# Software-pipelining the q/kv LoRA norm loop on the vector engine, plus removal of unused semaphores and helper parameters

A Trainium2 kernel in raw Bass, reviewed for correctness before it was run.

## The reference

~~~python
import jax, jax.numpy as jnp
from jax import lax
import numpy as np
D_MODEL = 1024
BATCH = 1
SEQ = 512
DEPTH = 1
CHUNK = 64
LEFT_CHUNKS = 8
BAND = (LEFT_CHUNKS + 1) * CHUNK
N_HEADS = 8
HEAD_DIM = 64
D_ATTN = N_HEADS * HEAD_DIM
D_CONV = 512
CONV_K = 31
MAX_REL = 128
D_FF = 2816
FFN_CONV_K = 3
EPS = 1e-6
NEG_INF = -1e30
IN_WIDTHS = (D_ATTN, D_ATTN, D_ATTN, D_CONV, D_CONV, D_MODEL, D_MODEL)
D_IN = D_ATTN * 3 + D_CONV * 2 + D_MODEL * 2
def rms_norm(x, g):
    xf = x.astype(jnp.float32)
    y = xf * lax.rsqrt(jnp.mean(xf * xf, axis=-1, keepdims=True) + EPS)
    return (y * g.astype(jnp.float32)).astype(x.dtype)
def layer_norm(x, g, b):
    xf = x.astype(jnp.float32)
    mu = jnp.mean(xf, axis=-1, keepdims=True)
    var = jnp.mean(jnp.square(xf - mu), axis=-1, keepdims=True)
    y = (xf - mu) * lax.rsqrt(var + EPS)
    return (y * g.astype(jnp.float32) + b.astype(jnp.float32)).astype(x.dtype)
def causal_dwconv(x, w, b):
    k = w.shape[0]
    y = lax.conv_general_dilated(
        x, w[:, None, :].astype(x.dtype), window_strides=(1,), padding=[(k - 1, 0)],
        dimension_numbers=('NWC', 'WIO', 'NWC'), feature_group_count=x.shape[-1])
    return y + b
def chunk_band(t):
    b, s, h, dh = t.shape
    nc = s // CHUNK
    tc = t.reshape(b, nc, CHUNK, h, dh)
    tp = jnp.pad(tc, ((0, 0), (LEFT_CHUNKS, 0), (0, 0), (0, 0), (0, 0)))
    band = jnp.stack([tp[:, j:j + nc] for j in range(LEFT_CHUNKS + 1)], axis=2)
    return band.reshape(b, nc, BAND, h, dh)
def chunked_rel_attention(q, k, v, rel_bias):
    b, s, _ = q.shape
    nc = s // CHUNK
    qc = q.reshape(b, nc, CHUNK, N_HEADS, HEAD_DIM)
    kb = chunk_band(k.reshape(b, s, N_HEADS, HEAD_DIM))
    vb = chunk_band(v.reshape(b, s, N_HEADS, HEAD_DIM))
    scores = jnp.einsum('bcqhd,bckhd->bhcqk', qc, kb).astype(jnp.float32) * (HEAD_DIM ** -0.5)
    qi = jnp.arange(CHUNK)
    kj = jnp.arange(BAND)
    rel = LEFT_CHUNKS * CHUNK + qi[:, None] - kj[None, :]
    idx = jnp.clip(rel, -MAX_REL, MAX_REL) + MAX_REL
    bias = rel_bias[:, idx].astype(jnp.float32)
    scores = scores + bias[None, :, None, :, :]
    key_chunk = jnp.arange(nc)[:, None] - LEFT_CHUNKS + (kj // CHUNK)[None, :]
    valid = key_chunk >= 0
    scores = jnp.where(valid[None, None, :, None, :], scores, NEG_INF)
    probs = jax.nn.softmax(scores, axis=-1).astype(v.dtype)
    out = jnp.einsum('bhcqk,bckhd->bcqhd', probs, vb)
    return out.reshape(b, s, D_ATTN)
def token_mixer(h, w_in, b_in, rel_bias, w_attn_o, w_dw, b_dw, g_ln, b_ln,
                w_conv_o, b_conv_o, w_mix_o):
    z = h @ w_in + b_in
    splits = list(np.cumsum(IN_WIDTHS)[:-1])
    q, k, v, glu_a, glu_b, gate_a, gate_b = jnp.split(z, splits, axis=-1)
    a = chunked_rel_attention(q, k, v, rel_bias) @ w_attn_o
    u = glu_a * jax.nn.sigmoid(glu_b)
    u = causal_dwconv(u, w_dw, b_dw)
    u = jax.nn.silu(layer_norm(u, g_ln, b_ln))
    cb = u @ w_conv_o + b_conv_o
    y = jax.nn.sigmoid(gate_a) * a + jax.nn.sigmoid(gate_b) * cb
    return y @ w_mix_o
def conv_ffn(h, w_up, w_dw, b_dw, w_down):
    u = causal_dwconv(h @ w_up, w_dw, b_dw)
    val, gt = jnp.split(u, 2, axis=-1)
    return (jax.nn.gelu(gt) * val) @ w_down
def first_inputs(seed: int = 0) -> dict:
    key = jax.random.key(seed)
    ks = jax.random.split(key, 26)
    L = DEPTH
    def nrm(k, shape, scale):
        return jax.random.normal(k, shape, jnp.float32) * scale
    def gain(k, shape):
        return 1.0 + 0.1 * jax.random.normal(k, shape, jnp.float32)
    return {
        "x": nrm(ks[0], (BATCH, SEQ, D_MODEL), 1.0),
        "c": nrm(ks[1], (BATCH, D_MODEL), 1.0),
        "w_ada": nrm(ks[2], (L, D_MODEL, 6 * D_MODEL), 0.5 * D_MODEL ** -0.5),
        "b_ada": nrm(ks[3], (L, 6 * D_MODEL), 0.01),
        "g_pre_mix": gain(ks[4], (L, D_MODEL)),
        "g_post_mix": gain(ks[5], (L, D_MODEL)),
        "w_in": nrm(ks[6], (L, D_MODEL, D_IN), D_MODEL ** -0.5),
        "b_in": nrm(ks[7], (L, D_IN), 0.01),
        "rel_bias": nrm(ks[8], (L, N_HEADS, 2 * MAX_REL + 1), 0.5),
        "w_attn_o": nrm(ks[9], (L, D_ATTN, D_MODEL), D_ATTN ** -0.5),
        "w_dw_conv": nrm(ks[10], (L, CONV_K, D_CONV), CONV_K ** -0.5),
        "b_dw_conv": nrm(ks[11], (L, D_CONV), 0.01),
        "g_conv_ln": gain(ks[12], (L, D_CONV)),
        "b_conv_ln": nrm(ks[13], (L, D_CONV), 0.01),
        "w_conv_o": nrm(ks[14], (L, D_CONV, D_MODEL), D_CONV ** -0.5),
        "b_conv_o": nrm(ks[15], (L, D_MODEL), 0.01),
        "w_mix_o": nrm(ks[16], (L, D_MODEL, D_MODEL), D_MODEL ** -0.5),
        "g_pre_ffn": gain(ks[17], (L, D_MODEL)),
        "g_post_ffn": gain(ks[18], (L, D_MODEL)),
        "w_up": nrm(ks[19], (L, D_MODEL, 2 * D_FF), D_MODEL ** -0.5),
        "w_dw_ffn": nrm(ks[20], (L, FFN_CONV_K, 2 * D_FF), FFN_CONV_K ** -0.5),
        "b_dw_ffn": nrm(ks[21], (L, 2 * D_FF), 0.01),
        "w_down": nrm(ks[22], (L, D_FF, D_MODEL), D_FF ** -0.5),
    }
def first_block(x, c, w_ada, b_ada, g_pre_mix, g_post_mix, w_in, b_in, rel_bias,
              w_attn_o, w_dw_conv, b_dw_conv, g_conv_ln, b_conv_ln, w_conv_o,
              b_conv_o, w_mix_o, g_pre_ffn, g_post_ffn, w_up, w_dw_ffn, b_dw_ffn,
              w_down):
    c_act = jax.nn.silu(c)
    for l in range(DEPTH):
        mod = c_act @ w_ada[l] + b_ada[l]
        sh_m, sc_m, gt_m, sh_f, sc_f, gt_f = [m[:, None, :] for m in jnp.split(mod, 6, axis=-1)]
        h = rms_norm(x, g_pre_mix[l]) * (1.0 + sc_m) + sh_m
        y = token_mixer(h, w_in[l], b_in[l], rel_bias[l], w_attn_o[l], w_dw_conv[l],
                        b_dw_conv[l], g_conv_ln[l], b_conv_ln[l], w_conv_o[l],
                        b_conv_o[l], w_mix_o[l])
        x = x + gt_m * rms_norm(y, g_post_mix[l])
        h = rms_norm(x, g_pre_ffn[l]) * (1.0 + sc_f) + sh_f
        y = conv_ffn(h, w_up[l], w_dw_ffn[l], b_dw_ffn[l], w_down[l])
        x = x + gt_f * rms_norm(y, g_post_ffn[l])
    return x
DEPTH_2 = 2
N_MIXERS = 2
PLE_DIM = 256
NEG_BIG = -1e30
A_HEADS = 16
A_KV_HEADS = 4
A_GROUP = A_HEADS // A_KV_HEADS
A_HEAD_DIM = D_MODEL // A_HEADS
A_WIDTH = A_HEADS * A_HEAD_DIM
A_KV_WIDTH = A_KV_HEADS * A_HEAD_DIM
A_IN = A_WIDTH + 2 * A_KV_WIDTH + A_WIDTH
WINDOW = 128
BLOCK = 128
B_HEADS = 16
B_NOPE = 64
B_ROPE = 32
B_VDIM = 64
B_WIDTH = B_HEADS * B_VDIM
Q_LORA = 384
KV_LORA = 256
B_IN = Q_LORA + KV_LORA + B_ROPE + B_WIDTH
ROPE_THETA = 10000.0
Q_BLOCK = 128
N_A = (DEPTH_2 + 1) // 2
N_B = DEPTH_2 // 2
def rms_norm_2(x, g):
    xf = x.astype(jnp.float32)
    y = xf * lax.rsqrt(jnp.mean(xf * xf, axis=-1, keepdims=True) + EPS)
    return (y * g.astype(jnp.float32)).astype(x.dtype)
def alibi_slopes(n):
    return 2.0 ** (-8.0 * jnp.arange(1, n + 1, dtype=jnp.float32) / n)
def rotate(x, cos, sin):
    half = x.shape[-1] // 2
    x1, x2 = x[..., :half], x[..., half:]
    return jnp.concatenate([x1 * cos - x2 * sin, x1 * sin + x2 * cos], axis=-1)
def windowed_gqa(u, w_in, sink, w_out):
    B_, S, _ = u.shape
    nb = S // BLOCK
    proj = u @ w_in
    q, k, v, z = jnp.split(proj, [A_WIDTH, A_WIDTH + A_KV_WIDTH, A_WIDTH + 2 * A_KV_WIDTH], axis=-1)
    q = q.reshape(B_, nb, BLOCK, A_KV_HEADS, A_GROUP, A_HEAD_DIM).swapaxes(0, 1)
    k = k.reshape(B_, S, A_KV_HEADS, A_HEAD_DIM)
    v = v.reshape(B_, S, A_KV_HEADS, A_HEAD_DIM)
    pad = ((0, 0), (BLOCK, BLOCK), (0, 0), (0, 0))
    kp = jnp.pad(k, pad)
    vp = jnp.pad(v, pad)
    scale = A_HEAD_DIM ** -0.5
    slopes = alibi_slopes(A_HEADS).reshape(A_KV_HEADS, A_GROUP)
    sink_l = sink.astype(jnp.float32).reshape(A_KV_HEADS, A_GROUP)
    qi = jnp.arange(BLOCK)
    kj = jnp.arange(3 * BLOCK)
    rel = (kj[None, :] - BLOCK) - qi[:, None]
    dist = jnp.abs(rel).astype(jnp.float32)
    in_window = jnp.abs(rel) <= WINDOW
    def block_fn(args):
        q_blk, b = args
        start = b * BLOCK
        k_blk = lax.dynamic_slice_in_dim(kp, start, 3 * BLOCK, axis=1)
        v_blk = lax.dynamic_slice_in_dim(vp, start, 3 * BLOCK, axis=1)
        s_pos = start - BLOCK + kj
        valid = in_window & ((s_pos >= 0) & (s_pos < S))[None, :]
        logits = jnp.einsum('bqkgd,bskd->bkgqs', q_blk, k_blk).astype(jnp.float32) * scale
        logits = logits - slopes[:, :, None, None] * dist
        logits = jnp.where(valid, logits, NEG_BIG)
        sink_col = jnp.broadcast_to(sink_l[None, :, :, None, None], logits.shape[:-1] + (1,))
        probs = jax.nn.softmax(jnp.concatenate([logits, sink_col], axis=-1), axis=-1)[..., :-1]
        return jnp.einsum('bkgqs,bskd->bqkgd', probs.astype(v_blk.dtype), v_blk)
    o = lax.map(block_fn, (q, jnp.arange(nb)))
    o = o.swapaxes(0, 1).reshape(B_, S, A_WIDTH)
    return (o * jax.nn.silu(z)) @ w_out
def mla(u, w_in, q_norm, w_qb, kv_norm, w_kvb, w_out):
    B_, S, _ = u.shape
    nb = S // Q_BLOCK
    proj = u @ w_in
    cq, ckv, k_rope, z = jnp.split(proj, [Q_LORA, Q_LORA + KV_LORA, Q_LORA + KV_LORA + B_ROPE], axis=-1)
    q = (rms_norm_2(cq, q_norm) @ w_qb).reshape(B_, S, B_HEADS, B_NOPE + B_ROPE)
    q_nope, q_rope = q[..., :B_NOPE], q[..., B_NOPE:]
    kv = (rms_norm_2(ckv, kv_norm) @ w_kvb).reshape(B_, S, B_HEADS, B_NOPE + B_VDIM)
    k_nope, v = kv[..., :B_NOPE], kv[..., B_NOPE:]
    half = B_ROPE // 2
    inv_freq = ROPE_THETA ** (-jnp.arange(half, dtype=jnp.float32) / half)
    ang = jnp.arange(S, dtype=jnp.float32)[:, None] * inv_freq[None, :]
    cos, sin = jnp.cos(ang).astype(u.dtype), jnp.sin(ang).astype(u.dtype)
    q_rope = rotate(q_rope, cos[:, None, :], sin[:, None, :])
    k_rope = rotate(k_rope, cos, sin)
    scale = (B_NOPE + B_ROPE) ** -0.5
    qn = q_nope.reshape(B_, nb, Q_BLOCK, B_HEADS, B_NOPE).swapaxes(0, 1)
    qr = q_rope.reshape(B_, nb, Q_BLOCK, B_HEADS, B_ROPE).swapaxes(0, 1)
    def block_fn(args):
        qn_b, qr_b = args
        logits = (jnp.einsum('bqhd,bshd->bhqs', qn_b, k_nope)
                  + jnp.einsum('bqhr,bsr->bhqs', qr_b, k_rope)).astype(jnp.float32) * scale
        probs = jax.nn.softmax(logits, axis=-1)
        return jnp.einsum('bhqs,bshd->bqhd', probs.astype(v.dtype), v)
    o = lax.map(block_fn, (qn, qr)).swapaxes(0, 1).reshape(B_, S, B_WIDTH)
    return (o * jax.nn.silu(z)) @ w_out
def second_inputs(seed: int = 0) -> dict:
    key = jax.random.key(seed)
    ks = jax.random.split(key, 18)
    f32 = jnp.float32
    nrm = lambda k, shape, s: jax.random.normal(k, shape, f32) * s
    gain = lambda k, shape: 1.0 + 0.05 * jax.random.normal(k, shape, f32)
    return {
        "x": jax.random.normal(ks[0], (BATCH, SEQ, D_MODEL), f32),
        "p": jax.random.normal(ks[1], (DEPTH_2, BATCH, SEQ, PLE_DIM), f32),
        "norm_g": gain(ks[2], (DEPTH_2, D_MODEL)),
        "a_w_in": nrm(ks[3], (N_A, D_MODEL, A_IN), D_MODEL ** -0.5),
        "a_sink": nrm(ks[4], (N_A, A_HEADS), 1.0),
        "a_w_out": nrm(ks[5], (N_A, A_WIDTH, D_MODEL), A_WIDTH ** -0.5),
        "b_w_in": nrm(ks[6], (N_B, D_MODEL, B_IN), D_MODEL ** -0.5),
        "b_q_norm": gain(ks[7], (N_B, Q_LORA)),
        "b_w_qb": nrm(ks[8], (N_B, Q_LORA, B_HEADS * (B_NOPE + B_ROPE)), Q_LORA ** -0.5),
        "b_kv_norm": gain(ks[9], (N_B, KV_LORA)),
        "b_w_kvb": nrm(ks[10], (N_B, KV_LORA, B_HEADS * (B_NOPE + B_VDIM)), KV_LORA ** -0.5),
        "b_w_out": nrm(ks[11], (N_B, B_WIDTH, D_MODEL), B_WIDTH ** -0.5),
        "ple_w": nrm(ks[12], (DEPTH_2, PLE_DIM, D_MODEL), PLE_DIM ** -0.5),
        "ple_norm_g": gain(ks[13], (DEPTH_2, D_MODEL)),
        "ple_w_gate": nrm(ks[14], (DEPTH_2, D_MODEL, D_MODEL), D_MODEL ** -0.5),
        "final_norm_g": gain(ks[15], (D_MODEL,)),
    }
def second_block(x, p, norm_g, a_w_in, a_sink, a_w_out, b_w_in, b_q_norm, b_w_qb,
              b_kv_norm, b_w_kvb, b_w_out, ple_w, ple_norm_g, ple_w_gate, final_norm_g):
    h = x
    for i in range(DEPTH_2):
        u = rms_norm_2(h, norm_g[i])
        j = i // N_MIXERS
        if i % N_MIXERS == 0:
            y = windowed_gqa(u, a_w_in[j], a_sink[j], a_w_out[j])
        else:
            y = mla(u, b_w_in[j], b_q_norm[j], b_w_qb[j], b_kv_norm[j], b_w_kvb[j], b_w_out[j])
        h = h + y
        gate = jax.nn.sigmoid(rms_norm_2(h, ple_norm_g[i]) @ ple_w_gate[i])
        h = h + (p[i] @ ple_w[i]) * gate
    return rms_norm_2(h, final_norm_g)
def setup_inputs(seed=0):
    out = dict(first_inputs(seed))
    for name, value in second_inputs(seed + 1).items():
        if name != "x":
            out[name + "_2"] = value
    return out
def reference(
    x, c, w_ada, b_ada, g_pre_mix, g_post_mix, w_in, b_in, rel_bias, w_attn_o, w_dw_conv,
    b_dw_conv, g_conv_ln, b_conv_ln, w_conv_o, b_conv_o, w_mix_o, g_pre_ffn, g_post_ffn, w_up,
    w_dw_ffn, b_dw_ffn, w_down, p_2, norm_g_2, a_w_in_2, a_sink_2, a_w_out_2, b_w_in_2,
    b_q_norm_2, b_w_qb_2, b_kv_norm_2, b_w_kvb_2, b_w_out_2, ple_w_2, ple_norm_g_2,
    ple_w_gate_2, final_norm_g_2,
):
    x = first_block(
        x, c, w_ada, b_ada, g_pre_mix, g_post_mix, w_in, b_in, rel_bias, w_attn_o, w_dw_conv,
        b_dw_conv, g_conv_ln, b_conv_ln, w_conv_o, b_conv_o, w_mix_o, g_pre_ffn, g_post_ffn,
        w_up, w_dw_ffn, b_dw_ffn, w_down,
    )
    return second_block(
        x, p_2, norm_g_2, a_w_in_2, a_sink_2, a_w_out_2, b_w_in_2, b_q_norm_2, b_w_qb_2,
        b_kv_norm_2, b_w_kvb_2, b_w_out_2, ple_w_2, ple_norm_g_2, ple_w_gate_2, final_norm_g_2,
    )
_drawn_inputs = setup_inputs
def setup_inputs(seed=0):
    import zlib
    import numpy as np
    out = dict(_drawn_inputs(seed))
    spreads = {}
    factors = {'b_ada': 3.992,
     'b_in': 8.0,
     'b_dw_conv': 8.0,
     'b_conv_ln': 8.0,
     'b_conv_o': 8.0,
     'b_dw_ffn': 8.0,
     'norm_g_2': 4.574,
     'a_sink_2': 64.0,
     'b_q_norm_2': 8.0,
     'b_kv_norm_2': 8.0,
     'ple_norm_g_2': 13.875}
    for name, (base, spread) in spreads.items():
        noise = np.random.default_rng([zlib.crc32(name.encode()), seed]).standard_normal(out[name].shape)
        drawn = base * np.exp(spread * noise) if base else spread * noise
        out[name] = __import__('jax').numpy.asarray(drawn.astype(out[name].dtype))
    for name, factor in factors.items():
        out[name] = (out[name] * factor).astype(out[name].dtype)
    return out
~~~

## The kernel before

This version passed the check below.

Parts that the change does not touch are left out, as marked.

~~~python
from contextlib import ExitStack
import numpy as np
import concourse.bass as bass
from concourse import mybir
F32 = mybir.dt.float32
F32R = mybir.dt.float32r
ALU = mybir.AluOpType
ACT = mybir.ActivationFunctionType
AX = mybir.AxisListType
P = 128
TOK = 512
D = 1024
KT = D // P
NT = TOK // P
EPS = 1e-6
H1 = 8
HD = 64
D_ATTN = H1 * HD
D_CONV = 512
CONV_K = 31
PAD = CONV_K - 1
CT = D_CONV // P
CHUNK = 64
MAX_REL = 128
D_FF = 2816
FT = D_FF // P
FFN_K = 3
A_HEADS, A_KV, A_GROUP = 16, 4, 4
WINDOW = 128
B_HEADS, B_NOPE, B_ROPE, B_V = 16, 64, 32, 64
Q_LORA, KV_LORA = 384, 256
QT, KVT = Q_LORA // P, KV_LORA // P
PLE = 256
PT_K = PLE // P
MASKED = -1e30
LOWEST = -3e38
CHW = KT * P
RAW = 2
SLOTS = 4
WEIGHT_LEAD = 3
LIN = 4
S_BANK, T_BANK = 4, 6
MOD_BANK, STAT_BANK = 6, 7
STAGES = [("glu", 8), ("qk", 8), ("v", 4), ("gates", 2 * KT), ("ac", KT), ("mix", KT), ("up", 2 * FT), ("down", FT),
# ... lines 45 to 47 left out
CH = {}
N_CHUNKS = 0
# ... lines 50 to 52 left out
VECS = [("c", KT), ("b_ada", 6 * KT), ("g_pre_mix", KT), ("g_post_mix", KT), ("b_in", 36), ("w_dw", CONV_K * CT),
# ... lines 54 to 56 left out
VO = {}
N_VECS = 0
# ... lines 59 to 61 left out
BI_Q, BI_K, BI_V, BI_GA, BI_GB, BI_A, BI_B = 0, 4, 8, 12, 16, 20, 28
SQ = {}
# ... lines 64 to 68 left out
ADA_LATE = [2, 4, 3, 5]
# ... lines 70 to 85 left out
    pieces = [p for p in pieces if p[1] < 8 and not (h == 0 and t == 0)]
    if t >= 1 and 1 <= h <= 8:
        pieces.append(("o", h - 1, t - 1, t))
    if t == 0 and h >= 2:
        pieces.append(("o", h - 2, 3, 4))
    return pieces
def mla_tiles():
    order = [("k", 0), ("q", 0)] + [("v", t) for t in range(NT)] + [("q", 1)]
    for i in range(NT * 8 + NT + 1):
        for kind, h, _, end in mla_pieces(*divmod(i, NT)):
            if end == {"k": KVT, "q": QT, "o": 4}[kind]:
                order.append((kind, h))
    return order
def build(nc, t_x, t_w, t_ada, t_vecs, t_ident, t_rope, t_rope_k, t_rel, t_alibi, t_sink, t_p, out):
    with ExitStack() as ctx:
        base0 = [None]
        def sb(name, shape, dt=F32):
            return ctx.enter_context(nc.sbuf_tensor(name, shape, dt))
        def sem(name):
            return ctx.enter_context(nc.semaphore(name))
        x = sb("x_resid", [P, KT, TOK])
        a_at = -(-nc.sbuf_base // 64) * 64
        sb("a_place", [P, 2 * KT * TOK + 16])
        a_hi = nc.alloc_sbuf_tensor_at("a_hi", [P, KT, TOK], F32R, offset=a_at)
        a_lo = nc.alloc_sbuf_tensor_at("a_lo", [P, KT, TOK], F32R, offset=a_at + 4 * KT * TOK)
        gate_b = nc.alloc_sbuf_tensor_at("gate_b", [P, KT, TOK], F32, offset=a_at)
        w_raw = sb("w_raw", [P, RAW, CHW])
        w_hi, w_lo = sb("w_hi", [P, SLOTS, CHW], F32R), sb("w_lo", [P, SLOTS, CHW], F32R)
        vecs = sb("vecs", [P, N_VECS])
        ident = sb("ident", [P, P])
        ones = sb("ones", [P, P])
# ... lines 117 to 187 left out
        zs3 = at("zs3", 68, [P, TOK])
        o_pair3 = at("o_pair3", 28, [P, 2, TOK])
        rope_k = at("rope_k", 70, [P, TOK])
        kr_r = at("kr_r", 88, [P, TOK])
        ps = ctx.enter_context(nc.psum_tensor("ps", [P, 8, TOK], F32))
        consts_in, x_in, rel_in, sink_in = sem("consts_in"), sem("x_in"), [sem(f"rel_in{i}") for i in range(2)], sem("sink_in")
        alibi_in, p_in, out_done = [sem(f"alibi_in{i}") for i in range(2)], sem("p_in"), sem("out_done")
        w_land = [sem(f"w_land{i}") for i in range(RAW)]
        w_hi_done, w_lo_done, down_step = sem("w_hi_done"), sem("w_lo_done"), sem("down_step")
        ada_land = [sem(f"ada_land{i}") for i in range(12)]
        ada_p_land, ada_p_used, vecs_in, conv_step_p = sem("ada_p_land"), sem("ada_p_used"), sem("vecs_in"), sem("conv_step_p")
        ada_g_land, ada_g_prod, ada_g_used = [sem(f"ada_g_land{i}") for i in range(2)], sem("ada_g_prod"), sem("ada_g_used")
        ada_p_prod, conv_prod = sem("ada_p_prod"), sem("conv_prod")
        o_full, o_hi = sem("o_full"), sem("o_hi")
        ada_used = sem("ada_used")
        sig_c, c_ready, mod_sum, mod_ready, gains = sem("sig_c"), sem("c_ready"), sem("mod_sum"), sem("mod_ready"), sem("gains")
        ones_set, margins = sem("ones_set"), sem("margins")
        sq_ready, sq_used, stat_free, rs_ready = sem("sq_ready"), sem("sq_used"), sem("stat_free"), sem("rs_ready")
        tmp_w, hi_done = sem("tmp_w"), sem("hi_done")
        lin_done = sem("lin_done")
        dve_step, act_step, conv_step = sem("dve_step"), sem("act_step"), sem("conv_step")
        s_done, s_free, m_ready, e_done = sem("s_done"), sem("s_free"), sem("m_ready"), sem("e_done")
        v_half, r_ready, p_ready, p_ready_act, t_done, pt_hi_done, pt_ready = sem("v_half"), sem("r_ready"), sem("p_ready"), sem("p_ready_act"), sem("t_done"), sem("pt_hi_done"), sem("pt_ready")
        rel_ready = sem("rel_ready")
        h_ready = {n: sem("ready_" + n) for n in (
            "h1", "glu_sig", "glu", "conv", "cs", "rope_k", "qk", "v", "o1_half", "o1", "ln_mean", "cv", "gate_sig", "gate_a", "y", "y_f", "x_mix", "h2",
            "u_val", "u_gate", "cf_val", "cf_gate", "gel", "g", "down", "y_d", "x_ffn",
            "in_a", "q_a", "k_a", "z_t", "z_sig", "z_a", "rcol", "v_a", "o2_half", "o2", "x_attn", "in_g", "p", "pl", "gt", "gsig", "x_ple",
            "in_b", "cq", "kr", "kr_sum", "cqn", "ln_sum", "cn", "cn_sig", "rcol_t", "z_tb", "z_sigb", "z_b", "v_b", "q_t", "q_r", "q_b", "k_b", "o3_half", "o3", "fin")}
        R = h_ready
        v_step = sem("v_step")
        def v(name, i=0, n=1):
            return vecs[:, VO[name] + i:VO[name] + i + n]
        evicted = []
        def plan(n, s, start=0, per=1):
            first = len(evicted)
            evicted.extend((s, start + per * (j + 1)) for j in range(n))
            return first
        LT = {}
        first = len(evicted)
        for f in range(CT):
            evicted.append((R["glu"], f + 1))
            evicted.append((R["glu_sig"], f + 1))
# ... lines 231 to 286 left out
                     lambda h, s: (va_hi[:, s, P * (h // 8):P * (h // 8) + P], va_lo[:, s, P * (h // 8):P * (h // 8) + P]),
                     p2, (pt2_hi, pt2_lo), band, lambda h: LT["o2"] + h, [[(0, 0, 2), (1, 0, 2), (2, 1, 2)], [(2, 2, 4), (3, 2, 4), (1, 2, 3)]])
        def mla(hf):
            order = mla_tiles()
            place = {kh: i for i, kh in enumerate(order)}
            a = Attn(8, n2 + 8 * NT * hf, half, lambda h: (q3_hi[0:96, h % 2, :], q3_lo[0:96, h % 2, :]),
                     lambda h: (k3_hi[0:96, h % 2, :], k3_lo[0:96, h % 2, :]),
                     lambda h, s: (vb_hi[:, s, P * (h // 2):P * (h // 2) + P], vb_lo[:, s, P * (h // 2):P * (h // 2) + P]),
                     p3, (pt3_hi, pt3_lo), full, lambda h: LT[f"b_h{hf}"] + place[("o", h)], [[(s, 0, 2) for s in range(4)], [(s, 2, 4) for s in range(4)]])
            a.q_lin = lambda h: LT[f"b_h{hf}"] + place[("q", h)]
            a.k_lin = lambda h: LT[f"b_h{hf}"] + place[("k", h)]
            a.hf = hf
            return a
        attn3 = [mla(0), mla(1)]
        used_at = {}
        def chunks_of(name, tiles, per=1, first=None):
            t0 = LT[name] if first is None else first
            for j in range(dict(STAGES)[name]):
                used_at[CH[name] + j] = (lin_done, t0 + tiles * (j + 1) // per)
        for name in ("glu", "qk", "gates", "mix", "up", "a_q", "a_k", "a_z", "a_out", "a_gate", "b_c", "b_z", "b_out", "b_gate"):
            chunks_of(name, 1)
        for j in range(3):
            used_at[CH["v"] + j] = (v_step, j + 1)
        used_at[CH["v"] + 3] = (lin_done, LT["v"] + NT)
        chunks_of("ac", 2)
        for j in range(FT):
            used_at[CH["down"] + j] = (down_step, j + 1)
        used_at[CH["a_v"]] = (v_step, 4)
        used_at[CH["a_v"] + 1] = (lin_done, LT["a_v"] + NT)
        for l in "ab":
            chunks_of(l + "_ple", KT // 2)
        for hf in range(2):
            used_at[CH[f"b_v{hf}"]] = (lin_done, LT[f"b_v{hf}"] + NT)
            for pair in range(4):
# ... lines 321 to 340 left out
        def _(pool):
# ... lines 342 to 351 left out
            pool.dma_start(sink[:, 0, :], t_sink.to_broadcast([P, A_HEADS])).then_inc(sink_in, 16)
            pool.wait_ge(mod_ready, 2)
            pool.memset(u_pad[:, :, 0:PAD], 0.0).then_inc(margins, 1)
            for k in range(2):
# ... lines 356 to 395 left out
            for u in range(16):
                if u == 0:
                    pool.wait_ge(lin_done, LT["o1"] + H1)
                if u == 5:
                    pool.wait_ge(R["cv"], CT)
                if u >= n_late:
                    pool.wait_ge(ada_used, 16 + u - n_late + 1)
# ... lines 403 to 408 left out
            pool.wait_ge(ada_used, 32)
            pool.wait_ge(R["y_f"], KT)
            pool.memset(u_ff[:, :, 0:U0], 0.0).then_inc(margins, 1)
            def pair_lo(pair, hi, lo, i, first, ready):
                pool.wait_ge(o_hi, first + i + 1)
                pool.tensor_tensor(lo[:, i, :], pair[:, i % 2, :], hi[:, i, :].bitcast(F32), ALU.subtract).then_inc(ready, 1)
                pool.wait_ge(ready, i + 1)
            for layer in range(2):
                if layer == 0:
                    pool.wait_ge(R["x_ffn"], KT)
                    pool.dma_start(rope_k[:, :], t_rope_k).then_inc(R["rope_k"], 16)
                    for h in range(A_HEADS):
                        if h >= 5 and h % 2:
# ... lines 422 to 427 left out
                else:
                    for g in range(16):
# ... lines 430 to 442 left out
                        for i in {4: (0,), 6: (1,), 7: (2, 3)}.get(g % 8, ()):
                            pair_lo(o_pair3, a_hi, a_lo, i0 + i, A_HEADS // 2, R["o3"])
                pool.wait_ge((R["o2"], R["o3"])[layer], 8)
                pool.dma_start(p_raw[:, :, :], t_p[layer]).then_inc(p_in, 16)
                for stage in ("out", "gate"):
# ... lines 448 to 450 left out
        def _(pe):
            events, squares = [0], [0]
            def mm3(o, w, r, start, stop, skip=False):
                pe.matmul(o, w[0], r[0], start=start, stop=False, skip_group_check=skip)
                pe.matmul(o, w[0], r[1], start=False, stop=False, skip_group_check=skip)
                return pe.matmul(o, w[1], r[0], start=False, stop=stop, skip_group_check=skip)
            def weights(n):
                pe.wait_ge(w_lo_done, n + 1)
                return w_hi[:, n % SLOTS, :], w_lo[:, n % SLOTS, :]
            def free_bank(tile):
                if tile >= LIN:
                    s, val = (R["y_d"], KT) if n_up <= tile < n_up + LIN else evicted[tile - LIN]
                    pe.wait_ge(s, val)
                return ps[:, tile % LIN, :]
            def cols(w, at, width=P):
                return tuple(part[:, at:at + width] for part in w)
            def tiles(name, n, src, ready=None, base=0, kt=KT, per=1, between=None):
                for f in range(n):
                    o = free_bank(LT[name] + f)
                    w = weights(CH[name] + f // per)
                    for k in range(kt):
                        if ready is not None:
                            pe.wait_ge(ready, base + k + 1)
                        m = mm3(o, cols(w, P * (f % per * kt + k)), (src[0][:, k, :], src[1][:, k, :]), k == 0, k == kt - 1)
                    m.then_inc(lin_done, 1)
                    if between is not None:
                        between(f)
            def token_tiles(tile, chunk, n_chunks, src, width, kt, base_step, skip=False):
                banks = [free_bank(tile + t) for t in range(NT)]
                per = kt // n_chunks
                for j in range(n_chunks):
                    w = weights(chunk + j)
                    for kk in range(per):
                        k = j * per + kk
                        for t in range(NT):
                            m = mm3(banks[t][:, 0:width], (src[0][:, k, P * t:P * t + P], src[1][:, k, P * t:P * t + P]),
                                    cols(w, kk * width, width), k == 0, k == kt - 1)
                            if k == kt - 1:
                                m.then_inc(lin_done, 1)
                            elif kk == per - 1 and t == NT - 1:
                                m.then_inc(v_step, 1)
            def begin_event():
                if events[0]:
# ... lines 494 to 502 left out
            def added_squares(name):
# ... lines 504 to 506 left out
                pe.wait_ge(sq_used, q + KT - 2)
                pe.matmul(ps[:, STAT_BANK, :], ones[:, :], sq[:, 0, :], start=True, stop=False).then_inc(sq_used, 1)
                pe.wait_ge(sq_ready, q + KT)
                pe.matmul(ps[:, STAT_BANK, :], ones[:, :], sq[:, 1, :], start=False, stop=True).then_inc(sq_used, 1)
                squares[0] += KT
            def mod_group(g, acc):
                pe.wait_ge(*((ada_g_used, KT - 1) if g == 2 else (ada_p_used, KT - 1) if g == 3 else
                             (ada_used, KT * (g + 1 if g < 2 else g - 1))))
                if g:
                    pe.wait_ge(mod_ready, g)
                for j in range(KT):
                    m = pe.matmul(ps[:, MOD_BANK, j:j + 1], acc[:, P * j:P * j + P], ones[:, 0:1], start=True, stop=True)
                m.then_inc(mod_sum, 1)
            def scores(a, h, t):
                n = a.n0 + NT * h + t
# ... lines 522 to 542 left out
            def values(a, h, part, keys_half=None):
# ... lines 544 to 553 left out
                if keys_half != 0:
                    m.then_inc((v_half, lin_done)[part], 1)
            def attention(a, before=None, after=None):
                pe.wait_ge(stat_free, events[0])
# ... lines 558 to 565 left out
                    if a not in attn3:
                        if t == 2 and 1 <= h <= a.heads:
                            values(a, h - 1, 0)
                        if t == 0 and 2 <= h <= a.heads + 1:
                            values(a, h - 2, 1)
                    if after is not None:
                        after(h, t)
            A, B = (a_hi, a_lo), (b_hi, b_lo)
            pe.wait_ge(ones_set, 1)
            for k in range(KT):
                square_sum(k, KT)
            mod_group(0, acc_a[:, 0, :])
            mod_group(1, acc_a[:, 1, :])
            tiles("glu", 8, A, R["h1"])
            tiles("qk", 8, A)
            token_tiles(LT["v"], CH["v"], 4, A, D_ATTN, KT, 0)
            def conv_norm(f):
                if f == 9:
                    pe.wait_ge(conv_step, CONV_K * (CT - 1))
                    pe.wait_ge(conv_step_p, CONV_K - 1)
                    pe.wait_ge(stat_free, events[0])
                    for k in range(CT):
                        m = pe.matmul(ps[:, STAT_BANK, :], ones[:, :], c_acc[:, k, :], start=(k == 0), stop=(k == CT - 1))
                    m.then_inc(R["ln_sum"], 1)
                if f == 12:
                    pe.wait_ge(R["ln_mean"], CT)
                    for k in range(CT):
                        square_sum(k, CT)
            tiles("gates", 2 * KT, A, between=conv_norm)
            mod_group(2, acc_g)
            pe.wait_ge(mod_ready, 3)
            pe.wait_ge(R["qk"], 8)
            pe.wait_ge(R["v"], NT)
            attention(attn1)
            pe.wait_ge(pt_ready, n1)
            pe.wait_ge(R["o1"], H1 // 2)
            mod_group(3, acc_p)
            for f in range(KT):
                w = weights(CH["ac"] + f)
                for j, src in enumerate(((qk_hi, qk_lo), (cv_hi, cv_lo))):
                    o = free_bank(LT["ac"] + 2 * f + j)
                    for k in range(CT):
                        if j:
                            pe.wait_ge(R["cv"], k + 1)
                        m = mm3(o, cols(w, P * (CT * j + k)), (src[0][:, k, :], src[1][:, k, :]), k == 0, k == CT - 1)
                    m.then_inc(lin_done, 1)
            mod_group(4, acc_b)
            tiles("mix", KT, (y_hi, y_lo), R["y"])
# ... lines 614 to 617 left out
            with pe.Fori(0, FT // 2) as i:
                for j in range(4):
# ... lines 620 to 623 left out
                    for k in range(KT):
                        if j == 0:
                            pe.wait_ge(R["h2"], k + 1)
                        m = mm3(ps[:, tile % LIN, :], cols(w, P * k), (a_hi[:, k, :], a_lo[:, k, :]), k == 0, k == KT - 1)
                    m.then_inc(lin_done, 1)
            pe.wait_ge(R["u_val"], up_free + FT)
            pe.wait_ge(R["u_gate"], up_free + FT)
            def down(k, n, slot, start, stop, ready):
                pe.wait_ge(w_lo_done, n)
                pe.wait_ge(R["g"], ready)
# ... lines 634 to 648 left out
            for k in range(KT):
                if k == 0:
                    pe.wait_ge(R["y_d"], 1)
                square_sum(k, KT)
            pe.wait_ge(R["y_d"], KT)
            for k in range(KT):
                square_sum(k, KT)
            tiles("a_q", KT, A, R["in_a"])
            tiles("a_k", 2, A)
            tiles("a_z", KT, A)
            pe.wait_ge(rs_ready, 6)
            begin_event()
            for t in range(NT):
                m = pe.transpose(ps[:, STAT_BANK, P * t:P * t + P], rs[:, 5 % 3, P * t:P * t + P], ident[:, :])
            m.then_inc(R["rcol_t"], 1)
            token_tiles(LT["a_v"], CH["a_v"], 2, A, 256, KT, 3)
            pe.wait_ge(R["q_a"], KT)
            pe.wait_ge(R["k_a"], 2)
            pe.wait_ge(R["v_a"], NT)
            attention(attn2)
            def rest(l, src, after, o_ready):
                pe.wait_ge(pt_ready, n2 if l == "a" else n2 + 16 * NT)
                pe.wait_ge(o_ready, 8)
                tiles(l + "_out", KT, src)
                added_squares(l + "_out")
                base = 0 if l == "a" else PT_K
                tiles(l + "_ple", KT, (p_hi, p_lo), R["p"], base, kt=PT_K, per=4)
                tiles(l + "_gate", KT, after, R["in_g"], 0 if l == "a" else KT)
            rest("a", B, A, R["o2"])
            tiles("b_c", 6, B, R["in_b"], between=lambda f: added_squares("a_gate") if f == 0 else None)
            def lora_norms(f):
# ... lines 680 to 683 left out
            tiles("b_z", KT, B, between=lora_norms)
            pe.wait_ge(R["cqn"], QT + KVT)
            pe.wait_ge(R["kr"], 3)
            for hf in range(2):
                a = attn3[hf]
                def project(tile, h, at, src, begin, end, n):
                    w = weights(CH[f"b_h{hf}"] + h // 2)
                    o = ps[:, tile % LIN, :]
# ... lines 692 to 695 left out
                    if end == n:
                        m.then_inc(lin_done, 1)
                def queries(h, begin=0, end=QT):
                    project(a.q_lin(h), h, h % 2 * QT, (cq_hi, cq_lo), begin, end, QT)
                def keys(h, begin=0, end=KVT):
                    project(a.k_lin(h), h, 2 * QT, (ck_hi, ck_lo), begin, end, KVT)
                def before(h):
                    pe.wait_ge(R["q_b"], 8 * hf + h + 1)
                    pe.wait_ge(R["k_b"], 8 * hf + h + 1)
                    if h == 0:
                        pe.wait_ge(R["v_b"], NT * (hf + 1))
                def after(h, t):
                    for kind, head, begin, end in mla_pieces(h, t):
                        if kind == "o":
                            values(a, head, begin // 2, begin % 2)
                        else:
                            (queries if kind == "q" else keys)(head, begin, end)
                keys(0)
                queries(0)
                token_tiles(LT[f"b_v{hf}"], CH[f"b_v{hf}"], 1, (ck_hi, ck_lo), TOK, KVT, 0)
                queries(1)
                attention(a, before, after)
            rest("b", A, B, R["o3"])
            added_squares("b_gate")
        @block.scalar
        def _(act):
            tmps, sqs, rss, evs, prods = [0], [0], [0], [0], [0]
            def split(n):
                if n >= N_CHUNKS:
                    return
                act.wait_ge(w_land[n % RAW], 16 * (n // RAW + 1))
                if n >= SLOTS:
                    act.wait_ge(*used_at[n - SLOTS])
                act.activation(w_hi[:, n % SLOTS, :], w_raw[:, n % RAW, :], ACT.Copy).then_inc(w_hi_done, 1)
            def hi_of_tmp(dst, n=None):
                act.wait_ge(tmp_w, tmps[0] + 1)
                act.activation(dst, tmp[:, tmps[0] % 2, :] if n is None else tmp[:, tmps[0] % 2, 0:n], ACT.Copy).then_inc(hi_done, 1)
                tmps[0] += 1
            def square(src, s, val, added=None):
# ... lines 735 to 738 left out
                slot = q % 2 if added is None else min(added, 1)
                act.activation(sq[:, slot, :], src, ACT.Square).then_inc(sq_ready, 1)
                sqs[0] += 1
            def rsqrt(n):
# ... lines 743 to 771 left out
            def turn_hi(a, h, t):
# ... lines 773 to 777 left out
                if t == 2 and h:
                    act.wait_ge(lin_done, a.lin(h - 1) + 1)
                act.activation(a.pt[0][:, b:e, P * t:P * t + P],
                               ps[:, T_BANK + n % 2, P * b:P * e].rearrange("p (s q) -> p s q", q=P), ACT.Copy).then_inc(pt_hi_done, 1)
            def attention(a, outs, after=None, first=None):
                for i in range(NT * a.heads + NT + 3):
                    h, t = divmod(i, NT)
# ... lines 785 to 796 left out
            def outs_of(bufs):
                return lambda i: hi_of_tmp(bufs[:, i, :])
            def pairs_of(pair, hi, first, base):
                def hi_part(i):
                    act.wait_ge(o_full, first + base + i + 1)
                    act.activation(hi[:, base + i, :], pair[:, (base + i) % 2, :], ACT.Copy).then_inc(o_hi, 1)
                return hi_part
            act.wait_ge(vecs_in, 16)
            act.activation(c_act[:, KT:2 * KT], v("c", 0, KT), ACT.Sigmoid).then_inc(sig_c, 1)
            for n in range(WEIGHT_LEAD - 1):
                split(n)
# ... lines 808 to 811 left out
            for k in range(KT):
                act.wait_ge(tmp_w, tmps[0] + 1)
                act.activation(a_hi[:, k, :], tmp[:, tmps[0] % 2, :], ACT.Identity, bias=mod[:, k:k + 1]).then_inc(hi_done, 1)
                tmps[0] += 1
            for f in range(CT):
                for j in range(2):
                    split(CH["glu"] + 2 * f + j + WEIGHT_LEAD)
                act.wait_ge(lin_done, LT["glu"] + 2 * f + 2)
                if f:
                    act.wait_ge(R["glu"], f)
                act.activation(sig[:, :], ps[:, (LT["glu"] + 2 * f + 1) % LIN, :], ACT.Sigmoid,
                               bias=v("b_in", BI_GB + f)).then_inc(R["glu_sig"], 1)
            def conv_products(n):
                for k in range(prods[0], min(prods[0] + n, CONV_K)):
                    src, w = u_pad[:, CT - 1, k:k + TOK], v("w_dw", k * CT + CT - 1)
                    if k == 0:
                        act.wait_ge(R["glu"], CT)
                        act.activation(c_acc[:, CT - 1, :], src, ACT.Identity, bias=v("b_dw", CT - 1), scale=w).then_inc(conv_prod, 1)
                    else:
# ... lines 831 to 841 left out
            for t in range(NT):
                act.wait_ge(lin_done, LT["v"] + t + 1)
                act.activation(v_hi[:, t, :], ps[:, (LT["v"] + t) % LIN, :], ACT.Copy).then_inc(hi_done, 1)
            for j in range(2 * KT):
                split(CH["gates"] + j + WEIGHT_LEAD)
                act.wait_ge(lin_done, LT["gates"] + j + 1)
                dst = x[:, j, :] if j < KT else gate_t[:, j - KT, :]
                act.activation(dst, ps[:, (LT["gates"] + j) % LIN, :], ACT.Sigmoid,
                               bias=v("b_in", BI_A + j)).then_inc(R["gate_sig"], 1)
                conv_products(2)
                if 5 <= j < 5 + KT:
# ... lines 853 to 860 left out
                if j == 13:
                    for k in range(CT):
                        act.wait_ge(R["cn"], k + 1)
                        if k >= 2:
                            act.wait_ge(R["cs"], k - 1)
                        act.activation(sq[:, k % 2, :], c_acc[:, k, :], ACT.Sigmoid, bias=v("b_ln", k),
                                       scale=v("g_ln", k)).then_inc(R["cn_sig"], 1)
            act.wait_ge(R["gate_sig"], 2 * KT)
            for k in range(KT):
                act.activation(gate_b[:, k, :], gate_t[:, k, :], ACT.Copy).then_inc(R["gate_sig"], 1)
            act.wait_ge(R["gate_sig"], 3 * KT)
            def ada_product(h, t):
# ... lines 873 to 1044 left out
        def _(dve):
# ... lines 1046 to 1287 left out
            def residual(y, order, i, ready):
# ... lines 1289 to 1298 left out
                steps[0] += KT
            dve.wait_ge(R["y_f"], KT)
            dve.wait_ge(x_in, 32)
            residual(y_f, range(KT), 1, R["x_mix"])
# ... lines 1303 to 1305 left out
            with dve.Fori(0, FT // 2) as i:
                for pair in range(2):
# ... lines 1308 to 1323 left out
                    slot = (t0 + pair) % 2
                    dve.tensor_tensor(tmp[:, slot, :], gel, c_val, ALU.mult).then_inc(tmp_w, 1)
                    dve.wait_ge(hi_done, i * 2 + (h0 + pair + 1))
                    at_k = bass.ds(i * (2 * TOK) + pair * TOK, TOK)
# ... lines 1328 to 1344 left out
            dve.wait_ge(R["y_d"], KT)
            def scaled_lo(lo_, hi, gain_, k, s, val, ready):
                his[0] += 1
                dve.wait_ge(s, val)
# ... lines 1349 to 1355 left out
            for f in range(KT):
                split(CH["a_q"] + f + WEIGHT_LEAD)
                src = bank(LT["a_q"] + f)
                slot = tmp_slot()
                dve.scalar_tensor_tensor(slot, src, HD ** -0.5, r, ALU.mult, ALU.mult).then_inc(tmp_w, 1)
                lo_of_tmp(b_lo[:, f, :], b_hi[:, f, :], R["q_a"])
            for f in range(2):
                split(CH["a_k"] + f + WEIGHT_LEAD)
                src = bank(LT["a_k"] + f)
                slot = tmp_slot()
                dve.tensor_tensor(slot, src, r, ALU.mult).then_inc(tmp_w, 1)
                lo_of_tmp(ka_lo[:, f, :], ka_hi[:, f, :], R["k_a"])
            def gate_out(name, z, f, t_sem):
# ... lines 1369 to 1381 left out
            dve.wait_ge(R["rcol_t"], 1)
            dve.tensor_copy(rcol[:, :], ps[:, STAT_BANK, :].rearrange("p (t q) -> p t q", q=P)[:, :, 0]).then_inc(stat_free, 1)
            dve.wait_ge(stat_free, 7)
            for t in range(NT + 1):
                if t >= 2 and t < NT:
                    dve.wait_ge(R["v_a"], t - 1)
                if t < NT:
                    src = bank(LT["a_v"] + t)
                    dve.tensor_scalar(tmp_slot()[:, 0:256], src[:, 0:256], rcol[:, t:t + 1], None, ALU.mult).then_inc(tmp_w, 1)
                if t:
                    slot = (tmps[0] - (2 if t < NT else 1)) % 2
                    lo(va_lo[:, t - 1, :], tmp[:, slot, 0:256], va_hi[:, t - 1, :], R["v_a"])
            dve.wait_ge(sink_in, 16)
            dve.tensor_scalar(sink[:, 1, :], sink[:, 0, :], -1.0, None, ALU.mult).then_inc(R["z_a"], 1)
            dve.wait_ge(R["z_a"], KT + 1)
            def gated(a, z, pair, half_sem, ready, base=0):
                def half_out(h):
# ... lines 1399 to 1405 left out
            def rest(l, after, nxt):
# ... lines 1407 to 1409 left out
                for k in range(KT):
                    split(CH[l + "_out"] + k + WEIGHT_LEAD)
                    dve.tensor_tensor(x[:, k, :], bank(LT[l + "_out"] + k), x[:, k, :], ALU.add).then_inc(R["x_attn"], 1)
                    scaled_lo(after[1], after[0], f"ple_g{i}", k, R["x_attn"], KT * i + k + 1, R["in_g"])
                    if k == KT // 2:
                        for kk in range(PT_K):
                            lo(p_lo[:, kk, :], p_raw[:, kk, :], p_hi[:, kk, :], R["p"])
                for k in range(KT):
                    if k % 4 == 0:
                        split(CH[l + "_ple"] + k // 4 + WEIGHT_LEAD)
                    dve.tensor_copy(pl[:, k, :], bank(LT[l + "_ple"] + k)).then_inc(R["pl"], 1)
                r = wait_rs()
                for k in range(KT):
                    split(CH[l + "_gate"] + k + WEIGHT_LEAD)
                    g = gs2[:, k % 2, :]
                    dve.tensor_tensor(g, bank(LT[l + "_gate"] + k), r, ALU.mult).then_inc(R["gt"], 1)
                    dve.wait_ge(R["gsig"], KT * i + k + 1)
                    dve.wait_ge(R["pl"], KT * i + k + 1)
                    step(dve.tensor_tensor(pl[:, k, :], pl[:, k, :], g, ALU.mult))
                    dve.tensor_tensor(x[:, k, :], x[:, k, :], pl[:, k, :], ALU.add).then_inc(R["x_ple"], 1)
                    if nxt is not None:
                        scaled_lo(nxt[1], nxt[0], "norm_b", k, R["x_ple"], KT * i + k + 1, R["in_b"])
            rest("a", (a_hi, a_lo), (b_hi, b_lo))
            r = wait_rs()
            for f in range(QT + KVT):
                split(CH["b_c"] + f + WEIGHT_LEAD)
                dve.tensor_tensor(cq_f[:, f, :], bank(LT["b_c"] + f), r, ALU.mult).then_inc(R["cq"], 1)
            split(CH["b_c"] + 5 + WEIGHT_LEAD)
            src = bank(LT["b_c"] + 5)
            dve.tensor_tensor(kr_f[64:128, :], src[64:128, :], r[64:128, :], ALU.mult).then_inc(R["kr"], 1)
            dve.wait_ge(R["kr"], 1)
            dve.wait_ge(R["rope_k"], 16)
            for f in range(2):
                split(CH["b_z"] + f + WEIGHT_LEAD)
            dve.tensor_tensor(kr_r[64:96, :], kr_f[96:128, :], rope_k[96:128, :], ALU.mult)
            step(dve.tensor_tensor(kr_f[64:96, :], kr_f[64:96, :], rope_k[64:96, :], ALU.mult))
            dve.tensor_tensor(kr_f[64:96, :], kr_f[64:96, :], kr_r[64:96, :], ALU.add).then_inc(R["kr_sum"], 1)
            dve.wait_ge(R["kr_sum"], 1)
            for b in range(2):
                lo(k3_lo[64:96, b, :], kr_f[64:96, :], k3_hi[64:96, b, :], R["kr"])
            dve.wait_ge(R["cq"], QT + KVT)
            gate_out("b_z", z3, 0, R["z_tb"])
            for part, (n0_, n_, name, hi, lo_) in enumerate(((0, QT, "q_norm", cq_hi, cq_lo), (QT, KVT, "kv_norm", ck_hi, ck_lo))):
                r2 = wait_rs()
                for k in range(n_):
                    slot = tmp_slot()
                    dve.scalar_tensor_tensor(slot, cq_f[:, n0_ + k, :], v(name, k), r2, ALU.mult, ALU.mult).then_inc(tmp_w, 1)
                    lo_of_tmp(lo_[:, k, :], hi[:, k, :], R["cqn"])
                if part == 0:
                    split(CH["b_z"] + 2 + WEIGHT_LEAD)
                    for f in range(1, 3):
                        gate_out("b_z", z3, f, R["z_tb"])
            silu_tiles("b_z", z3, zs3, R["z_tb"], R["z_sigb"], R["z_b"], 3, 3)
            for hf in range(2):
                a = attn3[hf]
                dve.wait_ge(w_lo_done, CH[f"b_v{hf}"] + WEIGHT_LEAD)
                split(CH[f"b_v{hf}"] + WEIGHT_LEAD)
                def key_lo(h):
                    src = bank(a.k_lin(h - h % 2))[64 * (h % 2):64 * (h % 2) + 64, :]
                    lo(k3_lo[0:64, h % 2, :], src, k3_hi[0:64, h % 2, :], R["k_b"])
                def query(h):
                    src = bank(a.q_lin(h))
                    if hf or h:
# ... lines 1473 to 1475 left out
                def query_lo(h):
                    lo(q3_lo[0:96, h % 2, :], q3_f[0:96, :], q3_hi[0:96, h % 2, :], R["q_b"])
                def first(h, t):
                    if t == 0 and h % 2 == 0 and 2 <= h <= 6:
                        key_lo(h + 1)
# ... lines 1481 to 1505 left out
def _weight_stream(i):
# ... lines 1507 to 1509 left out
    def out_tiles(w, group=1):
# ... lines 1511 to 1513 left out
        chunks.extend(t.reshape(n // group, P, group * kt * P))
    def row_chunks(w, per):
        r = rows(w)
        chunks.extend(r.reshape(-1, per, P, r.shape[2]).transpose(0, 2, 1, 3).reshape(r.shape[0] // per, P, -1))
# ... lines 1518 to 1575 left out
def kernel(**inputs):
# ... lines 1577 to 1601 left out
    args = [nc.dram_tensor(n, a.shape, mybir.dt.from_np(a.dtype), kind="ExternalInput").ap() for n, a in arrays.items()]
    args.append(nc.dram_tensor("out_0", (P, KT, TOK), F32, kind="ExternalOutput").ap())
# ... lines 1604 to 1608 left out
~~~

## The change

The vector engine's loop that scales the compressed q and kv tiles is overlapped with the scalar engine's rounding. Tile k is now scaled into the second `tmp` slot before the low part of tile k-1 is subtracted, so the engine no longer idles for a round trip on every tile. The scheme is the one already used for the `a_v` tiles. Semaphores, parameters and a variable that nothing uses are removed as well.

~~~diff
--- before.py
+++ after.py
@@ -97,9 +97,8 @@
                 order.append((kind, h))
     return order
 def build(nc, t_x, t_w, t_ada, t_vecs, t_ident, t_rope, t_rope_k, t_rel, t_alibi, t_sink, t_p, out):
     with ExitStack() as ctx:
-        base0 = [None]
         def sb(name, shape, dt=F32):
             return ctx.enter_context(nc.sbuf_tensor(name, shape, dt))
         def sem(name):
             return ctx.enter_context(nc.semaphore(name))
@@ -199,21 +198,21 @@
         ada_g_land, ada_g_prod, ada_g_used = [sem(f"ada_g_land{i}") for i in range(2)], sem("ada_g_prod"), sem("ada_g_used")
         ada_p_prod, conv_prod = sem("ada_p_prod"), sem("conv_prod")
         o_full, o_hi = sem("o_full"), sem("o_hi")
         ada_used = sem("ada_used")
-        sig_c, c_ready, mod_sum, mod_ready, gains = sem("sig_c"), sem("c_ready"), sem("mod_sum"), sem("mod_ready"), sem("gains")
+        sig_c, mod_sum, mod_ready, gains = sem("sig_c"), sem("mod_sum"), sem("mod_ready"), sem("gains")
         ones_set, margins = sem("ones_set"), sem("margins")
         sq_ready, sq_used, stat_free, rs_ready = sem("sq_ready"), sem("sq_used"), sem("stat_free"), sem("rs_ready")
         tmp_w, hi_done = sem("tmp_w"), sem("hi_done")
         lin_done = sem("lin_done")
-        dve_step, act_step, conv_step = sem("dve_step"), sem("act_step"), sem("conv_step")
+        dve_step, conv_step = sem("dve_step"), sem("conv_step")
         s_done, s_free, m_ready, e_done = sem("s_done"), sem("s_free"), sem("m_ready"), sem("e_done")
         v_half, r_ready, p_ready, p_ready_act, t_done, pt_hi_done, pt_ready = sem("v_half"), sem("r_ready"), sem("p_ready"), sem("p_ready_act"), sem("t_done"), sem("pt_hi_done"), sem("pt_ready")
         rel_ready = sem("rel_ready")
         h_ready = {n: sem("ready_" + n) for n in (
-            "h1", "glu_sig", "glu", "conv", "cs", "rope_k", "qk", "v", "o1_half", "o1", "ln_mean", "cv", "gate_sig", "gate_a", "y", "y_f", "x_mix", "h2",
+            "h1", "glu_sig", "glu", "cs", "rope_k", "qk", "v", "o1_half", "o1", "ln_mean", "cv", "gate_sig", "gate_a", "y", "y_f", "x_mix", "h2",
             "u_val", "u_gate", "cf_val", "cf_gate", "gel", "g", "down", "y_d", "x_ffn",
-            "in_a", "q_a", "k_a", "z_t", "z_sig", "z_a", "rcol", "v_a", "o2_half", "o2", "x_attn", "in_g", "p", "pl", "gt", "gsig", "x_ple",
+            "in_a", "q_a", "k_a", "z_t", "z_sig", "z_a", "v_a", "o2_half", "o2", "x_attn", "in_g", "p", "pl", "gt", "gsig", "x_ple",
             "in_b", "cq", "kr", "kr_sum", "cqn", "ln_sum", "cn", "cn_sig", "rcol_t", "z_tb", "z_sigb", "z_b", "v_b", "q_t", "q_r", "q_b", "k_b", "o3_half", "o3", "fin")}
         R = h_ready
         v_step = sem("v_step")
         def v(name, i=0, n=1):
@@ -298,12 +297,12 @@
             a.hf = hf
             return a
         attn3 = [mla(0), mla(1)]
         used_at = {}
-        def chunks_of(name, tiles, per=1, first=None):
-            t0 = LT[name] if first is None else first
+        def chunks_of(name, tiles):
+            t0 = LT[name]
             for j in range(dict(STAGES)[name]):
-                used_at[CH[name] + j] = (lin_done, t0 + tiles * (j + 1) // per)
+                used_at[CH[name] + j] = (lin_done, t0 + tiles * (j + 1))
         for name in ("glu", "qk", "gates", "mix", "up", "a_q", "a_k", "a_z", "a_out", "a_gate", "b_c", "b_z", "b_out", "b_gate"):
             chunks_of(name, 1)
         for j in range(3):
             used_at[CH["v"] + j] = (v_step, j + 1)
@@ -474,9 +473,9 @@
                         m = mm3(o, cols(w, P * (f % per * kt + k)), (src[0][:, k, :], src[1][:, k, :]), k == 0, k == kt - 1)
                     m.then_inc(lin_done, 1)
                     if between is not None:
                         between(f)
-            def token_tiles(tile, chunk, n_chunks, src, width, kt, base_step, skip=False):
+            def token_tiles(tile, chunk, n_chunks, src, width, kt):
                 banks = [free_bank(tile + t) for t in range(NT)]
                 per = kt // n_chunks
                 for j in range(n_chunks):
                     w = weights(chunk + j)
@@ -577,9 +576,9 @@
             mod_group(0, acc_a[:, 0, :])
             mod_group(1, acc_a[:, 1, :])
             tiles("glu", 8, A, R["h1"])
             tiles("qk", 8, A)
-            token_tiles(LT["v"], CH["v"], 4, A, D_ATTN, KT, 0)
+            token_tiles(LT["v"], CH["v"], 4, A, D_ATTN, KT)
             def conv_norm(f):
                 if f == 9:
                     pe.wait_ge(conv_step, CONV_K * (CT - 1))
                     pe.wait_ge(conv_step_p, CONV_K - 1)
@@ -660,9 +659,9 @@
             begin_event()
             for t in range(NT):
                 m = pe.transpose(ps[:, STAT_BANK, P * t:P * t + P], rs[:, 5 % 3, P * t:P * t + P], ident[:, :])
             m.then_inc(R["rcol_t"], 1)
-            token_tiles(LT["a_v"], CH["a_v"], 2, A, 256, KT, 3)
+            token_tiles(LT["a_v"], CH["a_v"], 2, A, 256, KT)
             pe.wait_ge(R["q_a"], KT)
             pe.wait_ge(R["k_a"], 2)
             pe.wait_ge(R["v_a"], NT)
             attention(attn2)
@@ -711,9 +710,9 @@
                         else:
                             (queries if kind == "q" else keys)(head, begin, end)
                 keys(0)
                 queries(0)
-                token_tiles(LT[f"b_v{hf}"], CH[f"b_v{hf}"], 1, (ck_hi, ck_lo), TOK, KVT, 0)
+                token_tiles(LT[f"b_v{hf}"], CH[f"b_v{hf}"], 1, (ck_hi, ck_lo), TOK, KVT)
                 queries(1)
                 attention(a, before, after)
             rest("b", A, B, R["o3"])
             added_squares("b_gate")
@@ -1450,12 +1449,17 @@
             dve.wait_ge(R["cq"], QT + KVT)
             gate_out("b_z", z3, 0, R["z_tb"])
             for part, (n0_, n_, name, hi, lo_) in enumerate(((0, QT, "q_norm", cq_hi, cq_lo), (QT, KVT, "kv_norm", ck_hi, ck_lo))):
                 r2 = wait_rs()
-                for k in range(n_):
-                    slot = tmp_slot()
-                    dve.scalar_tensor_tensor(slot, cq_f[:, n0_ + k, :], v(name, k), r2, ALU.mult, ALU.mult).then_inc(tmp_w, 1)
-                    lo_of_tmp(lo_[:, k, :], hi[:, k, :], R["cqn"])
+                for k in range(n_ + 1):
+                    if 2 <= k < n_:
+                        dve.wait_ge(R["cqn"], n0_ + k - 1)
+                    if k < n_:
+                        dve.scalar_tensor_tensor(tmp_slot(), cq_f[:, n0_ + k, :], v(name, k), r2, ALU.mult, ALU.mult
+                                                 ).then_inc(tmp_w, 1)
+                    if k:
+                        slot = (tmps[0] - (2 if k < n_ else 1)) % 2
+                        lo(lo_[:, k - 1, :], tmp[:, slot, :], hi[:, k - 1, :], R["cqn"])
                 if part == 0:
                     split(CH["b_z"] + 2 + WEIGHT_LEAD)
                     for f in range(1, 3):
                         gate_out("b_z", z3, f, R["z_tb"])
~~~

## The check

The check is the build for the chip, then a run in the instruction-level simulator with its race detector on. The run must end, and the outputs must be finite and agree with the reference within bounds. The ways it can end:

A. it passes
B. a data race: two accesses to the same memory (SBUF, PSUM or DRAM) that nothing orders, a PSUM bank conflict among them
C. a semaphore race: a wait that different increments can meet, or an increment or clear that is not ordered with a wait and can change what the wait sees
D. deadlock or hang: instructions wait on each other for ever, whether the build finds the cycle, the simulator stops, or the run times out
E. NaN or inf turns up in an output or on the way
F. wrong values: finite, but they differ from the reference by more than the check allows
G. a read of memory that was never written or still holds another tile's data, or an access out of bounds
H. the build refuses the kernel: no space, an operand or instruction that the hardware rules do not allow, or a check of the builder such as low-precision accumulation
I. the chip stops the program with an error

## The review, before the run

**Clean-up.** `base0`, `c_ready`, `act_step`, `R["conv"]` and `R["rcol"]` have no visible use. All three `token_tiles` calls lose the `base_step` argument that the signature loses; none of them passed `skip`. `chunks_of` keeps its two-argument calls; with `per=1` and `first=None` the value `t0 + tiles * (j + 1)` is unchanged. Only a use in a hidden line could break this.

**Slot arithmetic.** `tmp_slot()` advances `tmps[0]`. After the write of tile k, `tmps[0] - 2` names tile k-1. On the last trip, which makes no write, `tmps[0] - 1` names it. Both parities are right, and tile n_-1 is drained at `k == n_`.

**Counts.** There are still five `tmp_w` increments, five `hi_done` waits and five `cqn` increments. The PE's wait for `QT + KVT` is therefore met. ACT consumes the tiles in the same order. Writing one tile ahead adds no wait for ACT beyond its rounding of tiles already written, so there is no cycle. `cqn` is raised only by the vector engine.

**Read after write on `tmp`.** Each `lo` waits for `hi_done`. ACT raises that after waiting for `tmp_w`, so the write has landed. That wait also covers ACT's own read before the slot is reused.

**Write after read on `tmp`, part 0 (n_=3).** The order is W0, W1, L0, wait `cqn>=1`, W2, L1, L2. W2 reuses slot 0 after L0 has finished, which is safe. W0 and W1 follow the self-waits on `kr_sum` and `cq`, so older `tmp` readers are finished.

**Write after read on `tmp`, part 1 (n_=2).** This is the place that deserves the least trust. `2 <= k < n_` can never hold here, so the part contains no `cqn` wait. Number its tiles 3 and 4, and assume the first tile is in slot 0 (only relative parity matters). W3 reuses slot 1, last read by L1. W4 reuses slot 0, last read by L2.

- In the old order L1 came before W2. L2's `hi_done` wait implied W2 complete, and so L1 complete. L3's wait likewise covered L2 before W4.
- In the new order L1 is issued after W2, so L2's `hi_done` wait proves only L0 and W1. W4 is issued straight after W3, before L3's wait, so nothing proves L2 either.

What stands between the parts is `split(CH["b_z"] + 2 + WEIGHT_LEAD)`, `gate_out` for tiles 1 and 2, and `wait_rs()`.

- The split presumably waits for ACT's high part of that weight chunk, which follows the release of an older chunk.
- The gate tiles presumably wait for `lin_done`. PE tiles 1 and 2 of `b_z` take banks freed by `cq` 4 and 5, and their weights were split before part 0.
- `wait_rs` waits for ACT's statistics, which come from `cq_f`.

None of these visibly depends on L1, L2 or any later vector instruction. `z_tb` 2 and 3 would help only if ACT waited for them before the kv statistics. `zs3` is a single tile, which makes that unlikely.

The missing waits would be `cqn>=2` before W3 and `cqn>=3` before W4. The `a_v` loop has the same start condition, but it is preceded by `dve.wait_ge(stat_free, 7)` on the engine's own increment, which closes its prologue. That loop also waits on `v_a` purely for slot reuse within one engine, which suggests program order alone does not satisfy the detector. The Trainium skill's page "VectorE: DVE Perf Modes" also says the pipeline drain is no data fence between neighbouring vector instructions, though its measured cases are reads after writes.

The values should be right even so, because the reads are issued well before the writes. What remains open is whether a hidden helper self-waits, or whether the detector accepts four intervening instructions.

**Numerics and layout.** The operands, dtypes and shapes are the same as before. `lo` on the full 512 columns matches what `lo_of_tmp` did.

Chances: A 0.38, B 0.54, C 0.02, D 0.02, E 0.00, F 0.01, G 0.01, H 0.02, I 0.00.

Forecast: B

## The result

The version failed with a data race.

~~~text
RaceCondition: Single-core race (core 0)
WRITE(tmp) without proper synchronization with prior op READ(tmp) which is DVE instruction #1212, but this WRITE is only synchronized with DVE instructions through #1211.
Prior Instruction I-12331 : DVE TensorTensor wait:S[hi_done]>=110 out=[dt.float32r@cq_lo_112_set+512:[[1536, 128], [1, 512]]] in=[dt.float32@tmp_set+512:[[1024, 128], [1, 512]], dt.float32@cq_hi_111_set+512:[[1536, 128], [1, 512]]] op=AluOpType.subtract  update:S[ready_cqn]++1
Current Instruction I-12341 : DVE TensorScalarPtr wait:S[rs_ready]>=10 out=[dt.float32@tmp_set+512:[[1024, 128], [1, 512]]] in=[dt.float32@cq_f_115_set+1536:[[2560, 128], [1, 512]], dt.float32@vecs_set+463:[[489, 128], [1, 1]], dt.float32@rs_set:[[1536, 128], [1, 512]]] op0=AluOpType.mult reverse0=False op1=AluOpType.mult reverse1=False apply_transpose=False is_tensor_scalar_addr=False is_scalar_tensor_tensor=True is_tensor_tensor_scan=False negate_second_output=False  update:S[tmp_w]++1
~~~

## The repair

A later version passed the same check. Against the failing version:

~~~diff
--- before.py
+++ after.py
@@ -1445,18 +1445,20 @@
             dve.tensor_tensor(kr_f[64:96, :], kr_f[64:96, :], kr_r[64:96, :], ALU.add).then_inc(R["kr_sum"], 1)
             dve.wait_ge(R["kr_sum"], 1)
             for b in range(2):
                 lo(k3_lo[64:96, b, :], kr_f[64:96, :], k3_hi[64:96, b, :], R["kr"])
             dve.wait_ge(R["cq"], QT + KVT)
             gate_out("b_z", z3, 0, R["z_tb"])
             for part, (n0_, n_, name, hi, lo_) in enumerate(((0, QT, "q_norm", cq_hi, cq_lo), (QT, KVT, "kv_norm", ck_hi, ck_lo))):
                 r2 = wait_rs()
                 for k in range(n_ + 1):
+                    if part and k == 0:
+                        dve.wait_ge(R["cqn"], QT)
                     if 2 <= k < n_:
                         dve.wait_ge(R["cqn"], n0_ + k - 1)
                     if k < n_:
                         dve.scalar_tensor_tensor(tmp_slot(), cq_f[:, n0_ + k, :], v(name, k), r2, ALU.mult, ALU.mult
                                                  ).then_inc(tmp_w, 1)
                     if k:
                         slot = (tmps[0] - (2 if k < n_ else 1)) % 2
                         lo(lo_[:, k - 1, :], tmp[:, slot, :], hi[:, k - 1, :], R["cqn"])
                 if part == 0:
~~~

## Why

**The fault.** The rewritten loop issues the scaling of tile k before the subtract of tile k-1. It guards reuse of a `tmp` slot with this line:

`if 2 <= k < n_: dve.wait_ge(R["cqn"], n0_ + k - 1)`

The bound counts tiles within one part, but `tmp` is shared across both parts. `KVT` is 256 / 128 = 2, so in the kv part `2 <= k < 2` never holds. That part therefore has no `cqn` wait for the `tmp` readers left over from the q part.

Call the scalings W0 to W4 and the subtracts L0 to L4, over the five tiles. In the q part (`QT` = 3) the order is W0, W1, L0, wait `cqn` >= 1, W2, L1, L2. The kv part begins with W3 in slot 1 and W4 in slot 0. Slot 1 was last read by L1, and slot 0 by L2.

**The message.** The prior instruction reads `tmp_set+512` and writes `cq_lo_112_set+512`. That is slot 1 and q tile 1, so it is L1. The current instruction writes `tmp_set+512` and reads `cq_f_115_set+1536`. Since 1536 = 3 × 512, it is tile 3, which is trip k = 0 of the kv part, so it is W3.

L1 is #1212, and W3 is ordered only behind instructions through #1211. In code order W2 stands directly before L1. The bound therefore fits L2's `hi_done` wait: ACT raises `hi_done` after reading W2's output, which proves the vector engine's work up to W2 and nothing later.

The `split`, the two `gate_out` calls and `wait_rs()` all lie between L2 and W3. The last of these appears on W3 as `wait:S[rs_ready]>=10`. The bound already includes whatever they wait for, so none of them reaches L1.

In the old order each tile's subtract was issued before the next tile was scaled. L1 came before W2, so L2's wait on W2 also covered L1. Overlapping the tiles removed that implied ordering.

**The repair.** It adds `if part and k == 0: dve.wait_ge(R["cqn"], QT)` before W3. Each L raises `cqn` once when it completes, so 3 is reached only when L0, L1 and L2 have all finished. This orders W3 after L1 and W4 after L2.

It is a real cure, because the wait is on the readers' own completion. It cannot hang: all three increments come from instructions earlier in the vector engine's stream, and those need only ACT's rounding of tiles already written. The later version with this wait passed the same check.

Starting the existing guard from the running tile number, `n0_ + k >= 2`, would give `cqn` >= 2 before W3 and `cqn` >= 3 before W4. That is not run.

**Not involved.** The removed semaphores, the `token_tiles` and `chunks_of` parameters and `base0` play no part. The repair leaves them removed.

**Not settled.** The tool stopped at W3 against L1. No run shows whether W4 against L2 would also have been reported, though the code gives it the same gap. That #1211 is W2 is inferred from code order.

## On a chip

Probably only the checker objects: L1 and W3 sit in one vector queue with other vector instructions between them, and the Trainium skill's page "VectorE: DVE Perf Modes" measures stale data only for reads that closely follow a write, not for a write that follows an earlier read. Nothing shown measures this case on a chip, so harm is unlikely rather than excluded.

## The review in hindsight

The review was right. The step that decided it was working out the guard with `n_` = 2: "`2 <= k < n_` can never hold here, so the part contains no `cqn` wait". It then asked what was left to order W3 after L1.

It named the exact pair that the tool reports, "W3 reuses slot 1, last read by L1", and the missing `cqn` waits, which the repair covers with one wait for `cqn` >= 3 before W3. It was also right that the split, the gate tiles and `wait_rs` would not help.

One statement is inexact: "L2's `hi_done` wait proves only L0 and W1". ACT raises that count after reading W2's output, so the wait proves everything through W2 as well. The tool's bound of #1211, one before L1, fits this. The conclusion about L1 is unaffected.

## What to carry to other kernels

When a loop over a rotating buffer is overlapped, list the readers still outstanding at its end and check the first writes of the next loop that uses the same slots. A guard of the form `k >= bufs` on a per-loop index skips exactly those writes, and a short loop may never reach it. Also check which older waits gave ordering by implication: a wait that proved write n covered the previous read only while that read was issued before write n. The race detector did not accept program order on one engine in place of such a wait.
